# Completion signals for the sample's own key in the decode attention: relu and logit semaphores across PE, Activation and DVE

A Trainium2 kernel in raw Bass, reviewed for correctness before it was run.

## The reference

~~~python
import math
import jax, jax.numpy as jnp
from jax import lax
import numpy as np
D_MODEL = 1024
BATCH = 1
SEQ = 512
DEPTH = 2
DEC_BATCH = 8
DEC_SEQ = 1
PAST_LEN = 2048
PAGE_SIZE = 128
N_MIXERS = 2
N_GMLP = (DEPTH + 1) // 2
N_ATT = DEPTH // 2
CHUNK = 128
GMLP_WIDTH = 2 * D_MODEL
GMLP_GROUPS = 8
GMLP_GROUP_DIM = GMLP_WIDTH // GMLP_GROUPS
N_HEADS = 16
HEAD_DIM = D_MODEL // N_HEADS
N_KV_HEADS = 4
GROUP = N_HEADS // N_KV_HEADS
IDX_HEADS = 8
IDX_DIM = 64
TOPK_MAX = 256
Q_BLOCK = 128
ROPE_THETA = 10000.0
IDX_SCALE = (IDX_DIM ** -0.5) * (IDX_HEADS ** -0.5)
ATT_SIZES = (N_HEADS * HEAD_DIM, N_KV_HEADS * HEAD_DIM, N_KV_HEADS * HEAD_DIM,
             IDX_HEADS * IDX_DIM, IDX_DIM, IDX_HEADS)
ATT_PROJ = sum(ATT_SIZES)
PEER_HEADS = 8
N_KEYS = 128
N_EXPERTS = N_KEYS * N_KEYS
PEER_TOPK = 16
PEER_KEY_DIM = 256
PEER_HALF = PEER_KEY_DIM // 2
PEER_BLOCK = 128
EPS = 1e-6
kernel_name = "gmlp_dsa_peer_hybrid_step"
def _rms(x, g):
    xf = x.astype(jnp.float32)
    y = xf * lax.rsqrt(jnp.mean(xf * xf, axis=-1, keepdims=True) + EPS)
    return (y * g.astype(jnp.float32)).astype(x.dtype)
def _rope(x, pos):
    half = x.shape[-1] // 2
    inv = jnp.exp(-math.log(ROPE_THETA) * jnp.arange(half, dtype=jnp.float32) / half)
    ang = pos.astype(jnp.float32)[:, None] * inv[None, :]
    cos = jnp.cos(ang)[:, None, :]
    sin = jnp.sin(ang)[:, None, :]
    xf = x.astype(jnp.float32)
    x1, x2 = xf[..., :half], xf[..., half:]
    return jnp.concatenate([x1 * cos - x2 * sin, x2 * cos + x1 * sin], axis=-1).astype(x.dtype)
def _gmlp_mix(h, w_in, v_g, w_s, b_s, w_out):
    B, T, _ = h.shape
    uv = h @ w_in
    u, v = uv[..., :GMLP_WIDTH], uv[..., GMLP_WIDTH:]
    v = _rms(v, v_g)
    n_chunks = -(-T // CHUNK)
    pad = n_chunks * CHUNK - T
    vp = jnp.pad(v, ((0, 0), (0, pad), (0, 0))).reshape(B, n_chunks, CHUNK, GMLP_GROUPS, GMLP_GROUP_DIM)
    causal = jnp.tril(jnp.ones((CHUNK, CHUNK), dtype=bool))
    ws = jnp.where(causal, w_s, 0)
    mixed = jnp.einsum('gts,bcsgd->bctgd', ws, vp) + b_s.T[None, None, :, :, None]
    mixed = mixed.reshape(B, n_chunks * CHUNK, GMLP_WIDTH)[:, :T]
    return (u * mixed) @ w_out, v
def _att_project(h, w_in, qn_g, kn_g, ikn_g, pos):
    B, T, _ = h.shape
    p = h @ w_in
    splits = [int(s) for s in np.cumsum(ATT_SIZES)[:-1]]
    q, k, v, qi, ki, wi = jnp.split(p, splits, axis=-1)
    q = _rope(_rms(q.reshape(B, T, N_HEADS, HEAD_DIM), qn_g), pos)
    k = _rope(_rms(k.reshape(B, T, N_KV_HEADS, HEAD_DIM), kn_g), pos)
    v = v.reshape(B, T, N_KV_HEADS, HEAD_DIM)
    qi = _rope(qi.reshape(B, T, IDX_HEADS, IDX_DIM), pos)
    ki = _rope(_rms(ki, ikn_g)[:, :, None, :], pos)[:, :, 0]
    return q, k, v, qi, ki, wi
def _sparse_attend(q, qi, wi, ki_all, q_pos, n_keep, gather_kv):
    B, Tq = q.shape[0], q.shape[1]
    s = jax.nn.relu(jnp.einsum('bthd,bsd->bths', qi, ki_all))
    score = jnp.einsum('bths,bth->bts', s, wi).astype(jnp.float32) * IDX_SCALE
    key_pos = jnp.arange(ki_all.shape[1])
    admissible = key_pos[None, :] <= q_pos[:, None]
    score = jnp.where(admissible[None], score, -jnp.inf)
    _, idx = lax.top_k(score, n_keep)
    sel_ok = idx <= q_pos[None, :, None]
    k_sel, v_sel = gather_kv(idx)
    qg = q.reshape(B, Tq, N_KV_HEADS, GROUP, HEAD_DIM)
    logits = jnp.einsum('bthgd,btnhd->bthgn', qg, k_sel).astype(jnp.float32) * (HEAD_DIM ** -0.5)
    logits = jnp.where(sel_ok[:, :, None, None, :], logits, -jnp.inf)
    prob = jax.nn.softmax(logits, axis=-1).astype(v_sel.dtype)
    o = jnp.einsum('bthgn,btnhd->bthgd', prob, v_sel)
    return o.reshape(B, Tq, N_HEADS * HEAD_DIM)
def _take_rows(a, idx):
    return jax.vmap(lambda ab, ib: ab[ib])(a, idx)
def _att_prompt(h, w_in, qn_g, kn_g, ikn_g, w_out):
    B, S, _ = h.shape
    pos = jnp.arange(S)
    q, k, v, qi, ki, wi = _att_project(h, w_in, qn_g, kn_g, ikn_g, pos)
    n_keep = min(TOPK_MAX, S // 4)
    nb = S // Q_BLOCK
    def gather(idx):
        return _take_rows(k, idx), _take_rows(v, idx)
    def blocks(a):
        return a.reshape((B, nb, Q_BLOCK) + a.shape[2:]).swapaxes(0, 1)
    def one_block(args):
        qb, qib, wib, posb = args
        return _sparse_attend(qb, qib, wib, ki, posb, n_keep, gather)
    o = lax.map(one_block, (blocks(q), blocks(qi), blocks(wi), pos.reshape(nb, Q_BLOCK)))
    o = o.swapaxes(0, 1).reshape(B, S, N_HEADS * HEAD_DIM)
    return o @ w_out, k, v, ki
def _att_sample(h, ck, cv, cik, page_table, w_in, qn_g, kn_g, ikn_g, w_out):
    B, T, _ = h.shape
    pos = PAST_LEN + jnp.arange(T)
    q, k, v, qi, ki, wi = _att_project(h, w_in, qn_g, kn_g, ikn_g, pos)
    n_pages = PAST_LEN // PAGE_SIZE
    ki_past = cik[page_table].reshape(B, n_pages * PAGE_SIZE, IDX_DIM)
    ki_all = jnp.concatenate([ki_past, ki], axis=1)
    n_keep = min(TOPK_MAX, (PAST_LEN + T) // 4)
    def gather(idx):
        is_new = (idx >= PAST_LEN)[..., None, None]
        past = jnp.minimum(idx, PAST_LEN - 1)
        phys = jnp.take_along_axis(page_table, (past // PAGE_SIZE).reshape(B, -1), axis=1).reshape(idx.shape)
        off = past % PAGE_SIZE
        new = jnp.clip(idx - PAST_LEN, 0, T - 1)
        k_sel = jnp.where(is_new, _take_rows(k, new), ck[phys, off])
        v_sel = jnp.where(is_new, _take_rows(v, new), cv[phys, off])
        return k_sel, v_sel
    o = _sparse_attend(q, qi, wi, ki_all, pos, n_keep, gather)
    return o @ w_out, k, v, ki
def _peer(h, w_q, sub_k1, sub_k2, expert_u, expert_v):
    shape = h.shape
    x = h.reshape(-1, D_MODEL)
    n = x.shape[0]
    nb = -(-n // PEER_BLOCK)
    xp = jnp.pad(x, ((0, nb * PEER_BLOCK - n), (0, 0))).reshape(nb, PEER_BLOCK, D_MODEL)
    def one_block(xb):
        q = (xb @ w_q).reshape(PEER_BLOCK, PEER_HEADS, 2, PEER_HALF)
        s1 = jnp.einsum('thd,kd->thk', q[:, :, 0], sub_k1).astype(jnp.float32)
        s2 = jnp.einsum('thd,kd->thk', q[:, :, 1], sub_k2).astype(jnp.float32)
        v1, i1 = lax.top_k(s1, PEER_TOPK)
        v2, i2 = lax.top_k(s2, PEER_TOPK)
        cand = (v1[..., :, None] + v2[..., None, :]).reshape(PEER_BLOCK, PEER_HEADS, PEER_TOPK * PEER_TOPK)
        cand_idx = (i1[..., :, None] * N_KEYS + i2[..., None, :]).reshape(PEER_BLOCK, PEER_HEADS, PEER_TOPK * PEER_TOPK)
        top_s, top_pos = lax.top_k(cand, PEER_TOPK)
        eidx = jnp.take_along_axis(cand_idx, top_pos, axis=-1)
        gate = jax.nn.softmax(top_s, axis=-1)
        u = expert_u[eidx]
        act = jax.nn.gelu(jnp.einsum('thkd,td->thk', u, xb))
        vv = expert_v[eidx]
        return jnp.einsum('thk,thkd->td', (gate * act).astype(vv.dtype), vv)
    y = lax.map(one_block, xp).reshape(-1, D_MODEL)[:n]
    return y.reshape(shape)
def setup_inputs(seed: int = 0) -> dict:
    key = jax.random.key(seed)
    ks = jax.random.split(key, 24)
    n_pages = PAST_LEN // PAGE_SIZE
    n_used = DEC_BATCH * n_pages
    n_pool = (5 * n_used + 3) // 4
    f32 = jnp.float32
    def nrm(k, shape, scale):
        return jax.random.normal(k, shape, f32) * scale
    def gain(k, shape):
        return 1.0 + 0.02 * jax.random.normal(k, shape, f32)
    page_table = jax.random.permutation(ks[0], n_pool)[:n_used].reshape(DEC_BATCH, n_pages).astype(jnp.int32)
    return {
        "x_prompt": nrm(ks[1], (BATCH, SEQ, D_MODEL), 1.0),
        "x_sample": nrm(ks[2], (DEC_BATCH, DEC_SEQ, D_MODEL), 1.0),
        "cache_k": nrm(ks[3], (N_ATT, n_pool, PAGE_SIZE, N_KV_HEADS, HEAD_DIM), 1.0),
        "cache_v": nrm(ks[4], (N_ATT, n_pool, PAGE_SIZE, N_KV_HEADS, HEAD_DIM), 1.0),
        "cache_idx_k": nrm(ks[5], (N_ATT, n_pool, PAGE_SIZE, IDX_DIM), 1.0),
        "page_table": page_table,
        "norm_mix_g": gain(ks[6], (DEPTH, D_MODEL)),
        "norm_ffn_g": gain(ks[7], (DEPTH, D_MODEL)),
        "gmlp_w_in": nrm(ks[8], (N_GMLP, D_MODEL, 2 * GMLP_WIDTH), D_MODEL ** -0.5),
        "gmlp_v_g": gain(ks[9], (N_GMLP, GMLP_WIDTH)),
        "gmlp_w_s": nrm(ks[10], (N_GMLP, GMLP_GROUPS, CHUNK, CHUNK), CHUNK ** -0.5),
        "gmlp_b_s": gain(ks[11], (N_GMLP, GMLP_GROUPS, CHUNK)),
        "gmlp_w_out": nrm(ks[12], (N_GMLP, GMLP_WIDTH, D_MODEL), 0.5 * GMLP_WIDTH ** -0.5),
        "att_w_in": nrm(ks[13], (N_ATT, D_MODEL, ATT_PROJ), D_MODEL ** -0.5),
        "att_q_norm_g": gain(ks[14], (N_ATT, HEAD_DIM)),
        "att_k_norm_g": gain(ks[15], (N_ATT, HEAD_DIM)),
        "att_idx_k_norm_g": gain(ks[16], (N_ATT, IDX_DIM)),
        "att_w_out": nrm(ks[17], (N_ATT, N_HEADS * HEAD_DIM, D_MODEL), (N_HEADS * HEAD_DIM) ** -0.5),
        "peer_w_q": nrm(ks[18], (DEPTH, D_MODEL, PEER_HEADS * PEER_KEY_DIM), D_MODEL ** -0.5),
        "peer_sub_k1": nrm(ks[19], (DEPTH, N_KEYS, PEER_HALF), PEER_HALF ** -0.5),
        "peer_sub_k2": nrm(ks[20], (DEPTH, N_KEYS, PEER_HALF), PEER_HALF ** -0.5),
        "peer_u": nrm(ks[21], (DEPTH, N_EXPERTS, D_MODEL), D_MODEL ** -0.5),
        "peer_v": nrm(ks[22], (DEPTH, N_EXPERTS, D_MODEL), 0.1),
    }
def reference(x_prompt, x_sample, cache_k, cache_v, cache_idx_k, page_table,
              norm_mix_g, norm_ffn_g,
              gmlp_w_in, gmlp_v_g, gmlp_w_s, gmlp_b_s, gmlp_w_out,
              att_w_in, att_q_norm_g, att_k_norm_g, att_idx_k_norm_g, att_w_out,
              peer_w_q, peer_sub_k1, peer_sub_k2, peer_u, peer_v):
    xp, xs = x_prompt, x_sample
    kp_l, vp_l, ip_l, ks_l, vs_l, is_l, cv_l = [], [], [], [], [], [], []
    for layer in range(DEPTH):
        a = layer // N_MIXERS
        hp = _rms(xp, norm_mix_g[layer])
        hs = _rms(xs, norm_mix_g[layer])
        if layer % N_MIXERS == 0:
            op, _ = _gmlp_mix(hp, gmlp_w_in[a], gmlp_v_g[a], gmlp_w_s[a], gmlp_b_s[a], gmlp_w_out[a])
            os_, v_rows = _gmlp_mix(hs, gmlp_w_in[a], gmlp_v_g[a], gmlp_w_s[a], gmlp_b_s[a], gmlp_w_out[a])
            cv_l.append(v_rows)
        else:
            op, kp, vp, ip = _att_prompt(hp, att_w_in[a], att_q_norm_g[a], att_k_norm_g[a],
                                         att_idx_k_norm_g[a], att_w_out[a])
            os_, ksm, vsm, ism = _att_sample(hs, cache_k[a], cache_v[a], cache_idx_k[a], page_table,
                                             att_w_in[a], att_q_norm_g[a], att_k_norm_g[a],
                                             att_idx_k_norm_g[a], att_w_out[a])
            kp_l.append(kp); vp_l.append(vp); ip_l.append(ip)
            ks_l.append(ksm); vs_l.append(vsm); is_l.append(ism)
        xp = xp + op
        xs = xs + os_
        xp = xp + _peer(_rms(xp, norm_ffn_g[layer]), peer_w_q[layer], peer_sub_k1[layer],
                        peer_sub_k2[layer], peer_u[layer], peer_v[layer])
        xs = xs + _peer(_rms(xs, norm_ffn_g[layer]), peer_w_q[layer], peer_sub_k1[layer],
                        peer_sub_k2[layer], peer_u[layer], peer_v[layer])
    new_k_prompt = jnp.stack(kp_l)
    new_v_prompt = jnp.stack(vp_l)
    new_idx_k_prompt = jnp.stack(ip_l)
    new_k_sample = jnp.stack(ks_l)
    new_v_sample = jnp.stack(vs_l)
    new_idx_k_sample = jnp.stack(is_l)
    new_chunk_v_sample = jnp.stack(cv_l)
    return (xp, xs, new_k_prompt, new_v_prompt, new_idx_k_prompt,
            new_k_sample, new_v_sample, new_idx_k_sample, new_chunk_v_sample)
_drawn_inputs = setup_inputs
def setup_inputs(seed=0):
    import zlib
    import numpy as np
    out = dict(_drawn_inputs(seed))
    spreads = {}
    factors = {'norm_ffn_g': 4.304,
     'gmlp_v_g': 2.776,
     'gmlp_b_s': 3.549,
     'att_q_norm_g': 8.0,
     'att_k_norm_g': 2.892}
    for name, (base, spread) in spreads.items():
        noise = np.random.default_rng([zlib.crc32(name.encode()), seed]).standard_normal(out[name].shape)
        drawn = base * np.exp(spread * noise) if base else spread * noise
        out[name] = __import__('jax').numpy.asarray(drawn.astype(out[name].dtype))
    for name, factor in factors.items():
        out[name] = (out[name] * factor).astype(out[name].dtype)
    return out
~~~

## The kernel before

This version failed with a semaphore race:

~~~text
SemaphoreRace: DVE (I-30319) increments semaphore 198:s_relu_done from 8 to 9 and is not ordered after PE (I-12980)'s wait for it >= 8, which can be met by Activation (I-24208) (incremented it to 7), Activation (I-24209) (incremented it to 8) and also by Activation (I-24208) (incremented it to 7) and this update: on hardware the wait may pass after either.
~~~

Parts that the change does not touch are left out, as marked.

~~~python
import math
from contextlib import ExitStack
import numpy as np
import concourse.bass as bass
from concourse import mybir
F32 = mybir.dt.float32
F32R = mybir.dt.float32r
BF16 = mybir.dt.bfloat16
U32 = mybir.dt.uint32
I32 = mybir.dt.int32
ALU = mybir.AluOpType
ACT = mybir.ActivationFunctionType
AX = mybir.AxisListType.X
P = 128
D = 1024
KC = D // P
TP, TS = 512, 8
T = TP + TS
HT = T // 2
NB = 5
BLOCK = [(b * P, P) for b in range(4)] + [(TP, TS)]
EPS = 1e-6
WIDTH = 2 * D
VT = WIDTH // P
GROUPS = 8
NHEAD, NKV, HD, IH = 16, 4, 64, 8
PH, NK, TOPK = 8, 128, 16
HTN = 2 * PH
SLOTS = PH * TOPK
TG = 16
ND = 416
D0 = TP - ND
NSG = D0 // TG
NGR = NSG + 1
NDOT = NGR * TOPK
EDGE = 4
PAIRS = EDGE * TOPK + (TOPK - EDGE) * EDGE
NG = ND // TG
NDB = TP // P
SR = PH * TS
RB = 4
GRP = 8
LOW = -3.0e38
PHASES = [("v_in", VT), ("u_in", VT), ("w_out", VT), ("q0", HTN), ("s0", NK), ("y0", NK),
          ("att", 20), ("ao", 8), ("q1", HTN), ("s1", NK), ("y1", NK)]
BASE = {}
N_SLABS = 0
# ... lines 48 to 50 left out
LEN = dict(PHASES)
DVE_TILES = {}
# ... lines 53 to 56 left out
MIX_AFTER = [[]] * 4 + [[0], [1], [2], [3], [4], [5], [6, 7], [8], [9, 10], [11, 12], [13], [14, 15]]
ACT_TILES = {"s0": 0, "s1": NK}
# ... lines 59 to 64 left out
OUTS = {"yT": (P, KC, T), "chunk_v": (TS, WIDTH), "kT": (HD, NKV, T), "vT": (P, 2, T), "kiT": (HD, T)}
TILES = [("ki", 0), ("wi", 0)] + [("qi", j) for j in range(4)] + [("k", j) for j in range(NKV)] + [
    ("q", j) for j in range(8)] + [("v", j) for j in range(2)]
NORMED = {"ki": 2, "k": 1, "q": 0}
ROPED = {"ki", "k", "q", "qi"}
PAST, PAGES, NPOOL = 2048, 16, 160
SK = PAST + 1
UNIT = 4
NU = PAGES // UNIT
UK = UNIT * P
IDX_SCALE = (HD ** -0.5) * (IH ** -0.5)
KEEP_P, KEEP_S = 128, 256
LANES = P // TS
ITEMS = 4 * NHEAD
DIGITS = 32 // 4 + 3
STEPS = NU * TS
BESIDE = []
# ... lines 82 to 84 left out
TURN_AT = BESIDE[-1][-1] + 3
VALUES_AT = [TURN_AT + 2 + i * 26 // 16 for i in range(16)] + [48 + i for i in range(16)]
OUT = -1.0e30
def build(nc, a, outs, layers=2):
    LAST_L = layers - 1
    stop_slab = N_SLABS if layers == 2 else BASE["att"]
    es = ExitStack()
    with es:
        def sem(name):
            return es.enter_context(nc.semaphore(name))
        START = 16512
# ... lines 96 to 188 left out
        HG = TG // 2
# ... lines 190 to 231 left out
        rinv = take("rinv", [P, 64])
        m8 = take("m8", [P, 3, 8])
        qiM = take("qiM", [P, TS * (HD + 8)])
        assert take.end >= sq_at + 4 * KC * T
# ... lines 236 to 253 left out
        pT_s = again_take("pT_s", [P, PAGES, P])
        take = region(max(after_tiles, again_take.end))
        relu = prob
        idxs = take("idxs", [P, 4, 512])
# ... lines 258 to 281 left out
        qM = take("qM", [P, 2, TS * (P + 16)])
        logits = take("logits", [P, SK])
        h_take = region(h_at)
        relu_s = h_take("relu_s", [HD, SK])
        score = h_take("score", [P, SK])
        behind = h_take("behind", [P, SK])
        wiB = h_take("wiB", [HD, TS, LANES])
        passed = h_take("passed", [P, SK], BF16)
        qown = h_take("qown", [P, 2, P])
        qiown = h_take("qiown", [P, HD])
        tied = at("tied", [P, SK], F32, h_at)
        assert h_take.end <= h_at + 2 * 4 * KC * T
        acc = es.enter_context(nc.psum_tensor("acc", [P, 2, 2, 512], F32))
        misc = es.enter_context(nc.psum_tensor("misc", [P, 4, 512], F32))
        act_d = [nc.dram_tensor(f"act_d{l}", [NK, P, ND], F32).ap() for l in range(2)]
        gate_d = [nc.dram_tensor(f"gate_d{l}", [NG, P, NK, TG], F32).ap() for l in range(2)]
        route_d = [nc.dram_tensor(f"route_d{l}", [D0, 3, PH, TOPK], F32).ap() for l in range(2)]
        raw_loaded = [sem(f"raw_loaded{r}") for r in range(4)]
        hi_done, lo_done, slab_done = sem("hi_done"), sem("lo_done"), sem("slab_done")
        acc_free_dve, acc_free_act = sem("acc_free_dve"), sem("acc_free_act")
        loaded, x_loaded = sem("loaded"), sem("x_loaded")
        sq_done, sumsq_done, ms_done = sem("sq_done"), sem("sumsq_done"), sem("ms_done")
        rms_done, rstd_done, hf_done = sem("rms_done"), sem("rstd_done"), sem("hf_done")
        h_hi_done, h_lo_even, h_lo_odd = sem("h_hi_done"), sem("h_lo_even"), sem("h_lo_odd")
        vtr_done, vtok_done = sem("vtr_done"), sem("vtok_done")
        vss_done, vms_done, vrms_done = sem("vss_done"), sem("vms_done"), sem("vrms_done")
        vrstd_done, vnorm_done = sem("vrstd_done"), sem("vnorm_done")
        mix_done, mix_added, g_done = sem("mix_done"), sem("mix_added"), sem("g_done")
        g_hi_done, g_lo_done = sem("g_hi_done"), sem("g_lo_done")
        subk_loaded = sem("subk_loaded")
        score_done, score_taken = sem("score_done"), sem("score_taken")
        dve_step, act_step = sem("dve_step"), sem("act_step")
        gate_exp_in, gate_exp_done = sem("gate_exp_in"), sem("gate_exp_done")
        route_done, routeT_done = sem("route_done"), sem("routeT_done")
        slotT_done, hot_done, gate_mm = sem("slotT_done"), sem("hot_done"), sem("gate_mm")
        gate_taken = sem("gate_taken")
        gate_stored = [sem(f"gate_stored{r}") for r in range(2)]
        act_stored = [sem(f"act_stored{r}") for r in range(2)]
        group_loaded = [sem(f"group_loaded{r}") for r in range(2)]
        y_mult, y_hi_done, y_lo_done = sem("y_mult"), sem("y_hi_done"), sem("y_lo_done")
        qS_done, s_sc_done, s_sc_taken = sem("qS_done"), sem("s_sc_done"), sem("s_sc_taken")
        s_gate_in, s_gate_done, expertS_done = sem("s_gate_in"), sem("s_gate_done"), sem("expertS_done")
        route_stored, routeP_loaded, expertP_done = sem("route_stored"), sem("routeP_loaded"), sem("expertP_done")
        hS_done, h_rows_done = sem("hS_done"), sem("h_rows_done")
        rows_loaded = [sem(f"rows_loaded{r}") for r in range(RB)]
        rows_used, dot_act_done, weights_done = sem("rows_used"), sem("dot_act_done"), sem("weights_done")
        v_out_done, s_y_done, s_y_added = sem("v_out_done"), sem("s_y_done"), sem("s_y_added")
        first_loaded = sem("first_loaded")
        stored = sem("stored")
        att_loaded, sqh_done, traw_done = sem("att_loaded"), sem("sqh_done"), sem("traw_done")
        hs_done, hs_taken, rot_done = sem("hs_done"), sem("hs_taken"), sem("rot_done")
        rms_h_done, rope_done = sem("rms_h_done"), sem("rope_done")
        qM_ready, sel_ready = sem("qM_ready"), sem("sel_ready")
        prep_done, prep_taken = sem("prep_done"), sem("prep_taken")
        idx_done, relu_done, idx_added = sem("idx_done"), sem("relu_done"), sem("idx_added")
        unit_loaded = [sem(f"unit_loaded{r}") for r in range(4)]
        unit_used = sem("unit_used")
        s_new_done, s_relu_done = sem("s_new_done"), sem("s_relu_done")
        own_ready = sem("own_ready")
        s_score_done, s_score_taken = sem("s_score_done"), sem("s_score_taken")
        s_log_taken = sem("s_log_taken")
        log_done, log_taken, nmx_done = sem("log_done"), sem("log_taken"), sem("nmx_done")
        exp_done, ptr_done, pT_done, pv_done = sem("exp_done"), sem("ptr_done"), sem("pT_done"), sem("pv_done")
        o_done, oT_done, oT_hi, oT_lo = sem("o_done"), sem("oT_done"), sem("oT_hi"), sem("oT_lo")
        hit_ready, behind_loaded = sem("hit_ready"), sem("behind_loaded")
        digit_done = sem("digit_done")
        s_max_done, s_exp_done, s_prob_done = sem("s_max_done"), sem("s_exp_done"), sem("s_prob_done")
        s_ptr_done, s_pT_done = sem("s_ptr_done"), sem("s_pT_done")
        s_pv_done, oS_done = sem("s_pv_done"), sem("oS_done")
        kv_out = sem("kv_out")
        vout = sem("vout")
        dest = {"ki": lambda j: kiT[:], "wi": lambda j: wiT[:], "qi": lambda j: qiT[:, j, :],
                "k": lambda j: kT2[:, j, :], "v": lambda j: vA[:, j, :], "q": lambda j: qA[:, j, :]}
        oS_tok_done, oS_turned = sem("oS_tok_done"), sem("oS_turned")
        ra_done, ra_used, rrms_done, rrms_used = sem("ra_done"), sem("ra_used"), sem("rrms_done"), sem("rrms_used")
        block = es.enter_context(nc.Block())
        STEPS_OF = [((b + 1) * P - max(b * P, D0)) // HG for b in range(NDB)]
        STEP0 = [sum(STEPS_OF[:b]) for b in range(NDB)]
        ROUTE_SLABS = [20, 16, 16, 16]
        SLAB0 = [sum(ROUTE_SLABS[:b]) + STEP0[b] for b in range(NDB)]
        S_DONE = sum(ROUTE_SLABS) + sum(STEPS_OF)
        OPS = 2 * NDOT
        WINDOW_DOTS = 12
        STEP_DOTS = [[1] * 4, [1] * 4 + [0, 0] + [2, 1, 2, 1, 2, 2, 1, 2, 1, 2]]
        at_slab = []
        for b in range(NDB):
            lead = 5 if b == 0 else 3
            at_slab += [SLAB0[b] + lead + i * (ROUTE_SLABS[b] - lead - 1) // WINDOW_DOTS for i in range(WINDOW_DOTS)]
            for r, n in enumerate(STEP_DOTS[b > 0]):
                at_slab += [SLAB0[b] + ROUTE_SLABS[b] + r] * n
        at_slab += [NK + i for i in range(NDOT)]
        FETCH_AT = [n - 2 for n in at_slab]
        assert len(FETCH_AT) == OPS
        N_CONST = 10
        N_ATT = 13
        @block.sync
        def _(sp):
            def load(n, r):
                sp.dma_start(raw[r][:], a["slabs"][n].rearrange("p (c m) -> p c m", c=KC)).then_inc(
                    raw_loaded[r], 16)
            sp.dma_start(x[:], a["xT"]).then_inc(x_loaded, 16)
            for r in range(4):
                load(r, r)
            def next_load(q, r):
# ... lines 386 to 438 left out
            if layers == 2:
# ... lines 440 to 444 left out
                load_unit(0, 6)
                with sp.Fori(1, NU, 1) as u:
                    for b in range(0, TS, 2):
                        load_unit(u, b)
                with sp.Fori(0, TS, 1) as b:
                    for u in range(NU):
                        sp.wait_ge(unit_used, b * NU + (STEPS + u + 1))
                        for j in range(UNIT):
                            sp.dma_start(unit[u][:, j, 0:2 * P],
# ... lines 454 to 457 left out
        def _(pe):
# ... lines 459 to 557 left out
            def peer(l):
# ... lines 559 to 609 left out
                for b, (t0, w) in enumerate(BLOCK[:NDB]):
                    B = l * NDB + b
# ... lines 612 to 661 left out
            def attention():
# ... lines 663 to 711 left out
                              kT2[p0:p0 + HD, h // 4, 0:(b + 1) * P], start=True, stop=True).then_inc(log_done, 1)
                pe.wait_ge(qM_ready, 1)
                for k in range(STEPS):
                    u, b = divmod(k, TS)
                    r = b % 4
                    if k < IH:
                        for i in range(3):
                            index_of(3 * k + i)
                    if b == 0 and u >= 2:
                        pe.wait_ge(s_relu_done, 2 * (u - 1))
                        pe.wait_ge(s_log_taken, u - 1)
                    pe.wait_ge(unit_loaded[r], 16 * UNIT * (2 * u + b // 4 + 1))
                    for half in range(2):
                        rows = slice(half * HD, (half + 1) * HD)
                        pe.matmul((acc[0:HD, 1, u % 2, 0:UK // 2] if half == 0 else misc[0:HD, u % 2, 0:UK // 2]
                                   ).rearrange("p (j x) -> p j x", j=UNIT),
                                  qiM[rows, b * HD:(b + 1) * HD], unit[r][rows, :, 2 * P:2 * P + HD],
                                  start=b == 0, stop=b == TS - 1)
                    for p in range(2):
                        last = pe.matmul(misc[:, 2 + u % 2, :].rearrange("p (j x) -> p j x", j=UNIT),
                                         qM[:, p, b * P:(b + 1) * P], unit[r][:, :, p * P:(p + 1) * P],
                                         start=b == 0 and p == 0, stop=b == TS - 1 and p == 1)
                    last.then_inc(unit_used, 1)
                    if k == IH + 1:
                        pe.wait_ge(relu_done, 3 * IH)
                        for j in range(2):
                            for t in range(4):
                                last = pe.transpose(acc[:, 0, j, t * P:(t + 1) * P], vA[:, j, t * P:(t + 1) * P], ident[:])
                        last.then_inc(prep_done, 1)
                    if k == IH + 5:
                        pe.wait_ge(prep_taken, 2)
                        for j in range(2):
                            last = pe.transpose(acc[0:TS, 0, 0, j * P:(j + 1) * P], vA[:, j, TP:T], ident[:])
                        last.then_inc(prep_done, 1)
                pe.wait_ge(s_relu_done, 2 * (NU - 1))
                pe.wait_ge(s_log_taken, NU - 1)
                pe.wait_ge(own_ready, 3)
                pe.matmul(acc[0:HD, 1, 0, 0:TS], qiown[0:HD, :],
                          kiT[0:HD, TP:T], start=True, stop=True)
                for p in range(2):
                    last = pe.matmul(misc[:, 2, 0:TS], qown[:, p, :],
                                     knew[:, p, :], start=p == 0, stop=p == 1)
                last.then_inc(s_new_done, 1)
                for u in range(NU + 1):
                    n = UK if u < NU else 1
                    pe.wait_ge(s_relu_done, 2 * (NU - 1) if u == 0 else 2 * NU if u < NU else 2 * NU + 1)
                    if u == 1:
                        pe.wait_ge(prep_taken, 3)
                        log_of(0)
                        log_of(1)
                    if u >= 2:
                        pe.wait_ge(s_score_taken, u - 1)
                    pe.matmul(misc[:, u % 2, 0:n], wiB[:].rearrange("p b j -> p (b j)"),
                              relu_s[:, u * UK:u * UK + n], start=True, stop=True).then_inc(s_score_done, 1)
                pe.wait_ge(s_log_taken, NU + 1)
                def digit_of(k):
                    pe.wait_ge(hit_ready, k + 1)
                    pe.matmul(misc[:, 3, 0:1], lane_sum[:], hit[:], start=True, stop=True).then_inc(digit_done, 1)
                def turn_logits(k):
                    if k == 0:
                        pe.wait_ge(s_prob_done, 2)
                    if k >= 2:
                        pe.wait_ge(s_pT_done, k - 1)
                    if k < NU:
                        for j in range(UNIT):
                            g = k * UNIT + j
                            last = pe.transpose(misc[:, 2 + k % 2, j * P:(j + 1) * P], logits[:, g * P:(g + 1) * P],
                                                ident[:])
                    else:
                        last = pe.transpose(misc[0:TS, 2, 0:P], pnew[:], ident[:])
                    last.then_inc(s_ptr_done, 1)
                def s_values(k):
                    b, u = divmod(k, NU)
                    if k == 0:
                        pe.wait_ge(s_pT_done, NU + 1)
                    out = misc[b % 4 * 32:b % 4 * 32 + 32, 2, b // 4 * 2 * P:(b // 4 + 1) * 2 * P]
                    rows = slice(b // 2 * 32, b // 2 * 32 + 32)
                    pe.wait_ge(unit_loaded[u], 16 * UNIT * (2 * NU + b + 1))
                    for j in range(UNIT):
                        last = pe.matmul(out, pT_s[:, u * UNIT + j, rows], unit[u][:, j, 0:2 * P],
                                         start=u == 0 and j == 0, stop=False)
                    last.then_inc(unit_used, 1)
                    if u == NU - 1:
                        last = pe.matmul(out, pnewT[:, rows], v_tok[0:TS, 4, :], start=False, stop=True)
                        if b == TS - 1:
                            last.then_inc(s_pv_done, 1)
                def turn(i):
                    p, h = divmod(i, NHEAD)
                    b = 3 - p
                    pe.wait_ge(exp_done, i + 1)
                    if i >= 2:
                        pe.wait_ge(pT_done, i - 1)
                    if p and h in (1, 2):
                        pe.wait_ge(oT_lo, 2 * p)
                    for k in range(b + 1):
                        last = pe.transpose(acc[:, 1, i % 2, k * P:(k + 1) * P], prob[i % 4][:, k * P:(k + 1) * P],
                                            ident[:])
                    last.then_inc(ptr_done, 1)
                def pv(i):
                    b, h = 3 - i // NHEAD, i % NHEAD
# ... lines 812 to 826 left out
                def beside(i):
# ... lines 828 to 833 left out
                    if 3 <= i < ITEMS + 3:
                        pv(i - 3)
                pe.wait_ge(s_score_taken, NU + 1)
                for k in range(DIGITS):
                    digit_of(k)
                    for i in BESIDE[k]:
                        beside(i)
                for i in range(BESIDE[-1][-1] + 1, ITEMS + 4):
                    if TURN_AT <= i < TURN_AT + 3:
                        for k in range(2 * (i - TURN_AT), min(2 * (i - TURN_AT) + 2, NU + 1)):
                            turn_logits(k)
                    beside(i)
# ... lines 846 to 865 left out
        def _(act):
# ... lines 867 to 928 left out
            for b, (t0, w) in enumerate(BLOCK):
                if b:
                    act.wait_ge(vss_done, b)
                act.activation(junk[0:w, :], vtok[0:w, b, :], ACT.Square, accum_out=vss[0:w, b:b + 1]).then_inc(
                    vss_done, 1)
            act.wait_ge(vms_done, 2)
# ... lines 935 to 954 left out
            def peer(l):
# ... lines 956 to 978 left out
                J = NK // GRP
# ... lines 980 to 1000 left out
                for b, (t0, w) in enumerate(BLOCK[:NDB]):
                    B = l * NDB + b
# ... lines 1003 to 1021 left out
                    act.wait_ge(routeT_done, B + 1)
                    lo = max(t0, D0)
                    act.activation(idxT[:, :, lo - D0:t0 + P - D0],
                                   misc[:, 2, 0:2 * P].rearrange("p (k t) -> p k t", k=2)[:, :, lo - t0:P],
# ... lines 1026 to 1075 left out
            def attention():
# ... lines 1077 to 1110 left out
                def take_products(u, n):
                    keys = relu_s[:, u * UK:u * UK + n].rearrange("p (j h x) -> p j h x", j=UNIT, h=2)
                    act.activation(keys[:, :, 0], acc[0:HD, 1, u % 2, 0:UK // 2].rearrange(
                        "p (j x) -> p j x", j=UNIT), ACT.Relu).then_inc(s_relu_done, 1)
                    act.activation(keys[:, :, 1], misc[0:HD, u % 2, 0:UK // 2].rearrange(
                        "p (j x) -> p j x", j=UNIT), ACT.Relu).then_inc(s_relu_done, 1)
                    act.activation(logits[:, u * UK:u * UK + n], misc[:, 2 + (u % 2), 0:n], ACT.Copy).then_inc(
                        s_log_taken, 1)
                act.wait_ge(slab_done, base + 20)
                act.dma_start(behind[:], a["behind"].partition_broadcast(P)).then_inc(behind_loaded, 16)
                for k in range(STEPS):
# ... lines 1122 to 1138 left out
                    if k % 2 == 0 and 2 <= k and k + 3 < STEPS:
                        load_unit(k + 3)
                for u in range(NU + 1):
                    n = UK if u < NU else 1
                    act.wait_ge(s_score_done, u + 1)
                    act.activation(score[:, u * UK:u * UK + n], misc[:, u % 2, 0:n], ACT.Copy).then_inc(s_score_taken, 1)
                def exp_logits():
                    act.wait_ge(s_max_done, 1)
                    act.activation(logits[:], logits[:], ACT.Exp, bias=smx[:, 1:2], scale=HD ** -0.5,
                                   accum_out=smx[:, 2:3]).then_inc(s_exp_done, 1)
                def take_turned_logits(k):
                    act.wait_ge(s_ptr_done, k + 1)
                    if k < NU:
                        act.activation(pT_s[:, 4 * k:4 * k + 4, :], misc[:, 2 + k % 2, :].rearrange(
                            "p (k t) -> p k t", t=P), ACT.Copy).then_inc(s_pT_done, 1)
                    else:
                        act.activation(pnewT[:], misc[0:TS, 2, 0:P], ACT.Copy).then_inc(s_pT_done, 1)
                def exp_of(i):
# ... lines 1157 to 1159 left out
                    act.activation(prob[i % 4][:, 0:n], prob[i % 4][:, 0:n], ACT.Exp, bias=nmx[:, i:i + 1],
                                   scale=HD ** -0.5, accum_out=psums[:, i:i + 1]).then_inc(exp_done, 1)
                def take_turned(i):
                    b = 3 - i // NHEAD
# ... lines 1164 to 1168 left out
                for i in range(ITEMS + 4):
                    if i == BESIDE[-1][0]:
                        exp_logits()
                    if TURN_AT <= i < TURN_AT + 3:
                        for k in range(2 * (i - TURN_AT), min(2 * (i - TURN_AT) + 2, NU + 1)):
                            take_turned_logits(k)
                    if i >= NHEAD + 3 and (i - 3) % NHEAD == 0:
# ... lines 1176 to 1212 left out
        def _(dve):
# ... lines 1214 to 1295 left out
            def top16(values, scratch, w, best, where, n, between):
                for k in range(n):
                    dve.max(best(k)[:, 0:8], values(k)).then_inc(dve_step, step.up())
                dve.wait_ge(dve_step, step.at)
                between()
# ... lines 1301 to 1305 left out
                for k in range(n):
                    dve.max(best(k)[:, 8:16], scratch(k)).then_inc(dve_step, step.up())
                dve.wait_ge(dve_step, step.at)
                between()
# ... lines 1310 to 1313 left out
            def chosen(w, heads, values, scratch, kv, ki, kf, sums, sums2, tv, tp, td, rw, rwf, place, pick, out,
# ... lines 1315 to 1337 left out
                dve.scalar_tensor_tensor(rwf[0:w, 3], rwf[0:w, 1], float(-(TOPK - EDGE)), rwf[0:w, 0], ALU.add,
                                         ALU.max).then_inc(dve_step, step.up())
                dve.wait_ge(dve_step, step.at)
                dve.tensor_copy(place[0:w, 0], rwf[0:w, 3]).then_inc(dve_step, step.up())
# ... lines 1342 to 1346 left out
                dve.scalar_tensor_tensor(place[0:w, 1], rwf[0:w, 1], float(-EDGE * (TOPK - EDGE)), rwf[0:w, 0], ALU.add,
                                         ALU.max).then_inc(dve_step, step.up())
                dve.wait_ge(dve_step, step.at)
                between()
# ... lines 1351 to 1373 left out
            def routing(l, b, between):
                B = l * NDB + b
# ... lines 1376 to 1400 left out
            def dot(l, i):
# ... lines 1402 to 1408 left out
                dve.tensor_tensor_reduce(out=row, in0=acc[0:n, 1], in1=row, scale=1.0, scalar=0.0, op0=ALU.mult,
                                         op1=ALU.add, accum_out=dots[0:n, g, k:k + 1]).then_inc(rows_used, 1)
                if k == 2 and g + 1 < NGR:
                    group_rows(l, g + 1)
# ... lines 1413 to 1442 left out
            def peer(l):
# ... lines 1444 to 1457 left out
                for b in range(NDB):
                    B = l * NDB + b
# ... lines 1460 to 1476 left out
                    for r in range(STEPS_OF[b]):
                        for _ in range(STEP_DOTS[b > 0][r]):
                            next_dot()
                        half = H0 + STEP0[b] + r
                        one_hots(half, max(b * P, D0) - D0 + r * HG, r % 2, half < 2)
                W0 = l * NK
                J = NK // GRP
# ... lines 1484 to 1530 left out
            def attention():
# ... lines 1532 to 1617 left out
                def biased(i):
# ... lines 1619 to 1623 left out
                    dve.tensor_tensor_reduce(out=prob[i % 4][:, 0:n], in0=acc[:, 0, i % 2, 0:n], in1=idxs[:, b, 0:n],
                                             scale=1.0, scalar=LOW, op0=ALU.add, op1=ALU.max,
                                             accum_out=mx[:, i:i + 1]).then_inc(log_taken, 1)
                    dve.wait_ge(log_taken, i + 1)
                    dve.tensor_scalar(nmx[:, i:i + 1], mx[:, i:i + 1], -(HD ** -0.5), None, ALU.mult).then_inc(
# ... lines 1629 to 1656 left out
                def trials(values, at_least, wanted, k):
                    ordered(dve.tensor_scalar(passed[:], values, at_least, 0.0, ALU.is_ge, ALU.add,
                                              accum_out=count[:]))
                    dve.tensor_scalar(hit[:], count[:], wanted, None, ALU.is_ge).then_inc(hit_ready, 1)
                    if k:
# ... lines 1662 to 1664 left out
                def search():
                    dve.memset(bits[:], 0).then_inc(dve_step, step.up())
                    dve.memset(cutoff[:, 1:2], 0.0).then_inc(dve_step, step.up())
                    dve.wait_ge(dve_step, step.at)
                    dve.wait_ge(s_score_taken, NU + 1)
                    for k in range(8):
                        ordered(dve.tensor_tensor(trial[:], bits[:], lanes[:, k:k + 1], ALU.bitwise_or))
# ... lines 1672 to 1687 left out
                    ordered(dve.tensor_scalar(score[:], score[:], cutoff[:, 0:1], 0.0, ALU.is_gt, ALU.add,
                                              accum_out=count[:]))
                    ordered(dve.tensor_scalar(need[:], count[:], -1.0, float(KEEP_S), ALU.mult, ALU.add))
                    for k in range(3):
                        ordered(dve.tensor_tensor(limit[:].bitcast(F32), cutoff[:, 1:2], lane_step[:, k:k + 1],
                                                  ALU.add))
                        trials(tied[:], limit[:].bitcast(F32), need[:], 8 + k)
                        ordered(dve.scalar_tensor_tensor(cutoff[:, 1:2], misc[:, 3, 0:1], float(LANES ** (2 - k)),
                                                         cutoff[:, 1:2], ALU.mult, ALU.add))
                    ordered(dve.scalar_tensor_tensor(score[:], tied[:], cutoff[:, 1:2], score[:], ALU.is_ge, ALU.add))
                    ordered(dve.tensor_scalar(score[:], score[:], 0.0, OUT, ALU.is_equal, ALU.mult))
                for i in range(3 * IH):
                    b, h = 1 + i // IH, i % IH
                    n = (b + 1) * P
                    dve.wait_ge(relu_done, i + 1)
                    if h:
                        dve.wait_ge(idx_added, i)
                        dve.scalar_tensor_tensor(idxs[:, b, 0:n], relu[i % 2][:, 0:n], wi_tok[:, b, h:h + 1],
                                                 idxs[:, b, 0:n], ALU.mult, ALU.add).then_inc(idx_added, 1)
                    else:
                        dve.tensor_scalar(idxs[:, b, 0:n], relu[i % 2][:, 0:n], wi_tok[:, b, h:h + 1], None,
                                          ALU.mult).then_inc(idx_added, 1)
                dve.wait_ge(idx_added, 3 * IH)
                for b in range(1, 4):
                    diagonal = idxs[:, b, b * P:(b + 1) * P]
                    dve.tensor_tensor(diagonal, diagonal, cbias[:], ALU.add).then_inc(dve_step, step.up())
                dve.wait_ge(dve_step, step.at)
                for _ in range(KEEP_P // 8):
                    for b in range(1, 4):
                        dve.max(m8[:, b - 1, :], idxs[:, b, 0:(b + 1) * P]).then_inc(dve_step, step.up())
                    dve.wait_ge(dve_step, step.at)
                    for b in range(1, 4):
                        keys = idxs[:, b, 0:(b + 1) * P]
                        dve.match_replace(keys, m8[:, b - 1, :], keys, LOW).then_inc(dve_step, step.up())
                    dve.wait_ge(dve_step, step.at)
                for b in range(1, 4):
                    keys = idxs[:, b, 0:(b + 1) * P]
                    dve.tensor_scalar(keys, keys, LOW, OUT, ALU.not_equal, ALU.mult).then_inc(dve_step, step.up())
                dve.tensor_copy(idxs[:, 0, 0:P], cbias[:]).then_inc(dve_step, step.up())
                dve.wait_ge(dve_step, step.at)
                dve.tensor_copy(qiown[0:HD].rearrange("p (b w) -> p b w", w=IH),
                                diag(qiM[0:HD], HD + 8)[:, :, 0:IH]).then_inc(own_ready, 1)
                for p in range(2):
                    dve.tensor_copy(qown[:, p, :].rearrange("p (b w) -> p b w", w=NHEAD),
                                    diag(qM[:, p, :], P + 16)[:, :, 0:NHEAD]).then_inc(own_ready, 1)
                dve.wait_ge(s_new_done, 1)
                dve.tensor_tensor_reduce(out=m8[0:HD, 0, :], in0=acc[0:HD, 1, 0, 0:TS], in1=e64[:], scale=1.0, scalar=0.0,
                                         op0=ALU.mult, op1=ALU.add, accum_out=m8[0:HD, 1, 0:1]).then_inc(
                    dve_step, step.up())
                dve.tensor_tensor_reduce(out=m8[:, 2, :], in0=misc[:, 2, 0:TS], in1=e8[:], scale=1.0, scalar=0.0,
                                         op0=ALU.mult, op1=ALU.add, accum_out=logits[:, PAST:SK]).then_inc(s_log_taken, 1)
                dve.wait_ge(dve_step, step.at)
                dve.tensor_scalar(relu_s[:, PAST:SK], m8[0:HD, 1, 0:1], 0.0, None, ALU.max).then_inc(s_relu_done, 1)
                search()
                dve.wait_ge(s_log_taken, NU + 1)
                dve.tensor_tensor_reduce(out=logits[:], in0=logits[:], in1=score[:], scale=1.0, scalar=LOW,
                                         op0=ALU.add, op1=ALU.max, accum_out=smx[:, 0:1]).then_inc(
                    dve_step, step.up())
                dve.wait_ge(dve_step, step.at)
                dve.tensor_scalar(smx[:, 1:2], smx[:, 0:1], -(HD ** -0.5), None, ALU.mult).then_inc(s_max_done, 1)
                for i in BESIDE[-1]:
                    beside(i)
                dve.wait_ge(s_exp_done, 1)
                dve.reciprocal(smx[:, 3:4], smx[:, 2:3]).then_inc(dve_step, step.up())
                dve.wait_ge(dve_step, step.at)
                dve.tensor_scalar(logits[:], logits[:], smx[:, 3:4], None, ALU.mult).then_inc(s_prob_done, 1)
                dve.wait_ge(s_prob_done, 1)
                dve.tensor_scalar(pnew[:], e8[:], logits[:, PAST:SK], None, ALU.mult).then_inc(s_prob_done, 1)
                for i in range(BESIDE[-1][-1] + 1, ITEMS + 4):
                    beside(i)
                dve.wait_ge(oS_done, 1)
                dve.tensor_tensor(h_lo[:, :, TP:T], oS[:], h_hi[:, :, TP:T].bitcast(F32), ALU.subtract).then_inc(
                    oS_done, 1)
                for m in range(8):
                    dve.wait_ge(slab_done, BASE["ao"] + m + 1)
                    dve.tensor_tensor(halves(x[:, m, :]), halves(x[:, m, :]), acc[:, m % 2, :, 0:HT], ALU.add).then_inc(
                        acc_free_dve, 1)
                dve.wait_ge(acc_free_dve, DVE_TILES["ao"] + 8 + 2)
            n_traw = [0]
            peer(0)
            if layers == 2:
                dve.wait_ge(acc_free_dve, DVE_TILES["att"] + 2)
                norm(2)
                attention()
                norm(3)
                peer(1)
        @block.gpsimd
        def _(pool):
            def split(q, r):
                pool.wait_ge(hi_done, q * 4 + (r + 1))
                pool.tensor_tensor(w_lo[r][:], raw[r][:], w_hi[r][:].bitcast(F32), ALU.subtract).then_inc(
                    lo_done, 1)
            def ahead(q, r, last=False):
                if not last:
                    split(q + 1 if r >= 2 else q, (r + 2) % 4)
            def plain(q0, count):
                with pool.Fori(q0, q0 + count, 1) as q:
                    for r in range(4):
# ... lines 1786 to 1886 left out
def rotary():
    f = np.float32
    half = HD // 2
    inv = np.exp(f(-math.log(10000.0)) * np.arange(half, dtype=f) / f(half)).astype(f)
    pos = np.concatenate([np.arange(TP), np.full(TS, PAST)]).astype(f)
    ang = (pos[None, :] * inv[:, None]).astype(f)
    swap = np.zeros((P, P), f)
    for m in range(P):
        swap[m ^ half, m] = -1.0 if m % HD < half else 1.0
    return np.tile(np.cos(ang), (4, 1)).astype(f), np.tile(np.sin(ang), (4, 1)).astype(f), swap
def layout(i, layers=2):
# ... lines 1898 to 1913 left out
    arrays = {
# ... lines 1915 to 1927 left out
        "sel_t": np.tile(np.eye(TS, dtype=f), (PH, 1)),
        "sel_p": np.tile(np.eye(TG, dtype=f), (PH, 1)),
# ... lines 1930 to 1933 left out
    if layers == 2:
        cos, sin, swap = rotary()
        g = np.stack([np.tile(np.asarray(i[n])[0], 2) for n in ("att_q_norm_g", "att_k_norm_g", "att_idx_k_norm_g")], 1)
# ... lines 1937 to 1946 left out
        arrays |= {
# ... lines 1948 to 1951 left out
            "sel8": np.tile(np.eye(IH, dtype=f), (1, TS)),
            "e64": np.kron(np.eye(TS, dtype=f), np.ones((IH, 1), f)),
            "e8": own.astype(f), "lanes": lanes, "behind": np.arange(SK, 0, -1).astype(f),
            "lane_step": (lane[:, None] * LANES ** np.arange(2, -1, -1)).astype(f),
            "lane_sum": (own[:, lane_sample] & (lane > 0)[:, None]).astype(f),
# ... lines 1957 to 1962 left out
def kernel(**inputs):
# ... lines 1964 to 1967 left out
    a = {n: nc.dram_tensor(f"{n}_in", v.shape, mybir.dt.from_np(v.dtype), kind="ExternalInput").ap()
         for n, v in arrays.items()}
    outs = {n: nc.dram_tensor(f"{n}_out", s, F32, kind="ExternalOutput").ap() for n, s in OUTS.items()}
# ... lines 1971 to 1979 left out
~~~

## The change

The new token's index product and logit are produced by DVE, while the products of the 2048 cached keys are taken by Activation. The change gives DVE's two own-key results their own semaphore, `own_done`, so that `s_relu_done` and `s_log_taken` are raised by Activation alone. PE waits for both Activation's relu count and `own_done` before the last score matmul. Its wait before the digit search is lowered to Activation's logit count.

~~~diff
--- before.py
+++ after.py
@@ -336,9 +336,9 @@
         idx_done, relu_done, idx_added = sem("idx_done"), sem("relu_done"), sem("idx_added")
         unit_loaded = [sem(f"unit_loaded{r}") for r in range(4)]
         unit_used = sem("unit_used")
         s_new_done, s_relu_done = sem("s_new_done"), sem("s_relu_done")
-        own_ready = sem("own_ready")
+        own_ready, own_done = sem("own_ready"), sem("own_done")
         s_score_done, s_score_taken = sem("s_score_done"), sem("s_score_taken")
         s_log_taken = sem("s_log_taken")
         log_done, log_taken, nmx_done = sem("log_done"), sem("log_taken"), sem("nmx_done")
         exp_done, ptr_done, pT_done, pv_done = sem("exp_done"), sem("ptr_done"), sem("pT_done"), sem("pv_done")
@@ -753,18 +753,20 @@
                                      knew[:, p, :], start=p == 0, stop=p == 1)
                 last.then_inc(s_new_done, 1)
                 for u in range(NU + 1):
                     n = UK if u < NU else 1
-                    pe.wait_ge(s_relu_done, 2 * (NU - 1) if u == 0 else 2 * NU if u < NU else 2 * NU + 1)
+                    pe.wait_ge(s_relu_done, 2 * (NU - 1) if u == 0 else 2 * NU)
+                    if u == NU:
+                        pe.wait_ge(own_done, 2)
                     if u == 1:
                         pe.wait_ge(prep_taken, 3)
                         log_of(0)
                         log_of(1)
                     if u >= 2:
                         pe.wait_ge(s_score_taken, u - 1)
                     pe.matmul(misc[:, u % 2, 0:n], wiB[:].rearrange("p b j -> p (b j)"),
                               relu_s[:, u * UK:u * UK + n], start=True, stop=True).then_inc(s_score_done, 1)
-                pe.wait_ge(s_log_taken, NU + 1)
+                pe.wait_ge(s_log_taken, NU)
                 def digit_of(k):
                     pe.wait_ge(hit_ready, k + 1)
                     pe.matmul(misc[:, 3, 0:1], lane_sum[:], hit[:], start=True, stop=True).then_inc(digit_done, 1)
                 def turn_logits(k):
@@ -1734,11 +1736,11 @@
                 dve.tensor_tensor_reduce(out=m8[0:HD, 0, :], in0=acc[0:HD, 1, 0, 0:TS], in1=e64[:], scale=1.0, scalar=0.0,
                                          op0=ALU.mult, op1=ALU.add, accum_out=m8[0:HD, 1, 0:1]).then_inc(
                     dve_step, step.up())
                 dve.tensor_tensor_reduce(out=m8[:, 2, :], in0=misc[:, 2, 0:TS], in1=e8[:], scale=1.0, scalar=0.0,
-                                         op0=ALU.mult, op1=ALU.add, accum_out=logits[:, PAST:SK]).then_inc(s_log_taken, 1)
+                                         op0=ALU.mult, op1=ALU.add, accum_out=logits[:, PAST:SK]).then_inc(own_done, 1)
                 dve.wait_ge(dve_step, step.at)
-                dve.tensor_scalar(relu_s[:, PAST:SK], m8[0:HD, 1, 0:1], 0.0, None, ALU.max).then_inc(s_relu_done, 1)
+                dve.tensor_scalar(relu_s[:, PAST:SK], m8[0:HD, 1, 0:1], 0.0, None, ALU.max).then_inc(own_done, 1)
                 search()
                 dve.wait_ge(s_log_taken, NU + 1)
                 dve.tensor_tensor_reduce(out=logits[:], in0=logits[:], in1=score[:], scale=1.0, scalar=LOW,
                                          op0=ALU.add, op1=ALU.max, accum_out=smx[:, 0:1]).then_inc(
~~~

## The check

The check is the build for the chip, then a run in the instruction-level simulator with its race detector on. The run must end, and the outputs must be finite and agree with the reference within bounds. The ways it can end:

A. it passes
B. a data race: two accesses to the same memory (SBUF, PSUM or DRAM) that nothing orders, a PSUM bank conflict among them
C. a semaphore race: a wait that different increments can meet, or an increment or clear that is not ordered with a wait and can change what the wait sees
D. deadlock or hang: instructions wait on each other for ever, whether the build finds the cycle, the simulator stops, or the run times out
E. NaN or inf turns up in an output or on the way
F. wrong values: finite, but they differ from the reference by more than the check allows
G. a read of memory that was never written or still holds another tile's data, or an access out of bounds
H. the build refuses the kernel: no space, an operand or instruction that the hardware rules do not allow, or a check of the builder such as low-precision accumulation
I. the chip stops the program with an error

## The review, before the run

Constants: `PAGES = 16`, `UNIT = 4`, so `NU = 4`, `NU + 1 = 5`, and `STEPS = 32`.

**`s_relu_done`.** Only `take_products` on Activation raises it now, twice per unit, so it ends at 8. This agrees with the earlier message, in which Activation brought it to 8 and DVE to 9. PE waits for `2 * (u - 1)`, 6 and 8. One in-order engine raises it, so no mixture of increments can meet a wait early. The reported race is closed.

**`own_done`.** It starts at 0 and DVE raises it twice: at the `accum_out=logits[:, PAST:SK]` reduce and at the `relu_s[:, PAST:SK]` write. PE's only wait is for 2, the full total, at `u == NU`. That orders the one-column read of `relu_s` after its write. DVE reaches these instructions after `s_new_done`, which PE raises before the score loop, so there is no cycle here. Safe.

**PE's wait `pe.wait_ge(s_log_taken, NU)`.** It asks for 4, and Activation supplies 4. Activation's last read of `misc[:, 3]` (u = 3) is therefore done before `digit_of` writes that bank. DVE's read of `misc[:, 2, 0:TS]` is covered by `own_done` >= 2. `acc[0:HD, 1, 0]` is read by DVE's first reduce. DVE waits for that through `dve_step` before the relu write, so `own_done` covers it for the later `turn` writes.

**`s_log_taken` on DVE.** This place deserves the least trust. Increments after the change:
- Activation: `act.activation(logits[:, u * UK:u * UK + n], ...).then_inc(s_log_taken, 1)`, once per `take_products`. The same function raises `s_relu_done` twice, and 8 relu increments mean four calls, hence 4 here.
- DVE: formerly one from the own-key reduce, now moved to `own_done`.

The total is 4. After `search()`, however, DVE still executes `dve.wait_ge(s_log_taken, NU + 1)`, which asks for 5. The diff shows this line as unchanged context. No other increment is visible, and an extra one in the omitted lines would have upset the old total of 5.

**Trace to that point.** Activation copies five score pieces, so `s_score_taken` reaches 5 and `search()` starts. PE answers each `hit_ready` with `digit_done`, so the 11 digit rounds can finish. DVE then stops at >= 5 with the semaphore at 4.

`s_max_done` is never raised, so Activation stops in `exp_logits()`. `s_prob_done` stays at 0, so PE cannot pass `turn_logits(0)`, if it has not already stopped for a `log_taken`-driven step. Nothing downstream can raise `s_log_taken`. The stall is permanent and does not depend on timing.

**What the line should have said.** `s_log_taken` >= `NU` would cover Activation's columns, and `own_done` DVE's own accumulator column. The program does not get as far as any hazard there.

**Other checks.**
- Semaphore budget: `s_relu_done` is number 198 and about 34 named semaphores follow it. The extra one stays below the 256 per core that the Trainium skill's overview page gives.
- Shapes, dtypes, layouts and arithmetic are untouched by the diff.
- Uninitialised reads: `logits[:, PAST:SK]` and `relu_s[:, PAST:SK]` are still written before use.
- An earlier failure would need a different race between the old report and the end of `search()`. Among the semaphores visible there, `s_score_done`, `s_score_taken`, `hit_ready` and `digit_done` each have one incrementing engine.

Chances: A 2%, B 3%, C 5%, D 87%, E 0.5%, F 1%, G 0.5%, H 0.5%, I 0.5%.

Forecast: D

## The result

The version deadlocked.

~~~text
DeadlockException: Deadlock detected!
simulate(): machine quiescent with 11 timeline(s) still parked — deadlock:
  core 0 I-13213: parked on SemWait { wait: SyncWait { sync_type: semaphore, id: 209, ant_name: Some("pT_done"), wait_mode: sem_ge_imm, wait_value: Some(14), wait_reg: None }, receive_overhead_ns: 12 }
  core 0 I-24290: parked on DeviceAcquire { device: Engine { engine: Activation, component: WAIT_STAGE }, role: OTHER, parts: DeviceParts { mask: 65535, mode: 0 } }
  core 0 I-24290: parked on SemWait { wait: SyncWait { sync_type: semaphore, id: 218, ant_name: Some("s_max_done"), wait_mode: sem_ge_imm, wait_value: Some(1), wait_reg: None }, receive_overhead_ns: 8 }
  core 0 I-24292: parked on DeviceAcquire { device: Engine { engine: Activation, component: WAIT_STAGE }, role: OTHER, parts: DeviceParts { mask: 65535, mode: 0 } }
  core 0 I-30612: parked on SemWait { wait: SyncWait { sync_type: semaphore, id: 203, ant_name: Some("s_log_taken"), wait_mode: sem_ge_imm, wait_value: Some(5), wait_reg: None }, receive_overhead_ns: 7 }
  core 0 I-30614: parked on DeviceAcquire { device: Engine { engine: DVE, component: WAIT_STAGE }, role: OTHER, parts: DeviceParts { mask: 65535, mode: 0 } }
  core 0 I-30616: parked on DeviceAcquire { device: Engine { engine: DVE, component: WAIT_STAGE }, role: OTHER, parts: DeviceParts { mask: 65535, mode: 0 } }
  core 0 I-35918: parked on SemWait { wait: SyncWait { sync_type: semaphore, id: 104, ant_name: Some("hi_done"), wait_mode: sem_ge_reg, wait_value: None, wait_reg: Some("Pool_tmp_35915") }, receive_overhead_ns: 35 }
  core 0 I-35920: parked on DeviceAcquire { device: Engine { engine: Pool, component: WAIT_STAGE }, role: OTHER, parts: DeviceParts { mask: 65535, mode: 0 } }
  core 0 I-37573: parked on SemWait { wait: SyncWait { sync_type: semaphore, id: 196, ant_name: Some("unit_used"), wait_mode: sem_ge_reg, wait_value: None, wait_reg: Some("SP_tmp_1736") }, receive_overhead_ns: 0 }
  core 0 I-38290: parked on DeviceAcquire { device: Engine { engine: DVE, component: WAIT_STAGE }, role: OTHER, parts: DeviceParts { mask: 65535, mode: 0 } }
  The program has branches, so an instruction said to be still to come may never run.
  Core 0: DVE is stuck at I-30612 (CustomDveAnt, kernel.py:1745): s_log_taken (Sem203) is 4 and must be >= 5. Everything found on this core that adds to it has run; ACT I-24211 (Activation, kernel.py:1119) is the last in program order.
[cut]
~~~

## The repair

A later version passed the same check. Against the failing version:

~~~diff
--- before.py
+++ after.py
@@ -1735,19 +1735,20 @@
                 dve.wait_ge(s_new_done, 1)
                 dve.tensor_tensor_reduce(out=m8[0:HD, 0, :], in0=acc[0:HD, 1, 0, 0:TS], in1=e64[:], scale=1.0, scalar=0.0,
                                          op0=ALU.mult, op1=ALU.add, accum_out=m8[0:HD, 1, 0:1]).then_inc(
                     dve_step, step.up())
                 dve.tensor_tensor_reduce(out=m8[:, 2, :], in0=misc[:, 2, 0:TS], in1=e8[:], scale=1.0, scalar=0.0,
                                          op0=ALU.mult, op1=ALU.add, accum_out=logits[:, PAST:SK]).then_inc(own_done, 1)
                 dve.wait_ge(dve_step, step.at)
                 dve.tensor_scalar(relu_s[:, PAST:SK], m8[0:HD, 1, 0:1], 0.0, None, ALU.max).then_inc(own_done, 1)
                 search()
-                dve.wait_ge(s_log_taken, NU + 1)
+                dve.wait_ge(s_log_taken, NU)
+                dve.wait_ge(own_done, 2)
                 dve.tensor_tensor_reduce(out=logits[:], in0=logits[:], in1=score[:], scale=1.0, scalar=LOW,
                                          op0=ALU.add, op1=ALU.max, accum_out=smx[:, 0:1]).then_inc(
                     dve_step, step.up())
                 dve.wait_ge(dve_step, step.at)
                 dve.tensor_scalar(smx[:, 1:2], smx[:, 0:1], -(HD ** -0.5), None, ALU.mult).then_inc(s_max_done, 1)
                 for i in BESIDE[-1]:
                     beside(i)
                 dve.wait_ge(s_exp_done, 1)
                 dve.reciprocal(smx[:, 3:4], smx[:, 2:3]).then_inc(dve_step, step.up())
~~~

## Why

**The fault.** The change moved an increment from one semaphore to another but left one wait counting on it. DVE's own-key reduce, which writes `accum_out=logits[:, PAST:SK]`, used to end in `.then_inc(s_log_taken, 1)` and now ends in `.then_inc(own_done, 1)`. PE's wait was lowered to match, to `pe.wait_ge(s_log_taken, NU)`. The DVE wait after `search()` was not lowered: `dve.wait_ge(s_log_taken, NU + 1)`.

**The arithmetic.** `NU` is `PAGES // UNIT` = 16 // 4 = 4. Activation's `take_products` raises `s_log_taken` once per call and `s_relu_done` twice. The earlier report has Activation bringing `s_relu_done` to 8, which is four calls. So `s_log_taken` ends at 4, and DVE asks for 5. The message says the same: DVE is stuck because `s_log_taken` "is 4 and must be >= 5", and everything found that adds to it has run.

**How the rest stops.** In DVE's code the wait stands after `search()` and before the reduce over `logits[:]`. The increment of `s_max_done` follows that reduce, so it never runs.

Activation calls `exp_logits()` when `i == BESIDE[-1][0]`, and its first line is `act.wait_ge(s_max_done, 1)`. This is the parked wait on `s_max_done` >= 1. In Activation's code it stands after the last `s_log_taken` increment, so Activation holds back nothing that DVE needs. DVE waits for an increment that does not exist; Activation waits for DVE.

The parked wait on `pT_done` >= 14 fits PE's `pv`, whose wait is in lines left out. `take_turned` on Activation is the likely source of that semaphore, but its increment is in lines left out too. The wait on `unit_used` fits SP's second loop, whose later steps need the increments of PE's `s_values`. Pool's wait on `hi_done` is also parked; the lines that raise `hi_done` are left out. None of these adds to `s_log_taken`.

**The repair.** `dve.wait_ge(s_log_taken, NU)` removes the deadlock: it asks for 4, which Activation supplies, and so covers Activation's columns of `logits`.

`dve.wait_ge(own_done, 2)` restores the part of the old wait that covered DVE's own write of `logits[:, PAST:SK]`. Both `own_done` increments stand before `search()` in DVE's code, so this wait can be met. It plays no part in ending the deadlock. The order it states also seems to hold already: `search()` waits for `s_score_taken` >= 5, and PE issues the fifth score matmul only after `pe.wait_ge(own_done, 2)`. A version with only the first line was not run.

The two lines together cure the fault rather than silence the check. Every write of `logits` that the reduce reads is still covered by a wait, and the repaired version passed, outputs included.

**Not settled.** The original race report named only `s_relu_done`. The evidence does not show that moving the `s_log_taken` increment was needed at all. Leaving that increment and both `NU + 1` waits as they were, and splitting only the relu count, was not run.

## On a chip

It would also hang a chip: the simulator found no further increment of `s_log_taken` on the core, and the printed code shows none, so the wait cannot be met at any timing. The Trainium skill's page on debugging hangs names unsatisfiable semaphore waits as one cause of kernel-level hangs; no chip run is shown.

## The review in hindsight

The forecast was right. The deciding step was to list every increment of `s_log_taken` after the change and compare the total with every remaining wait, including the one shown only as context: "The total is 4. After `search()`, however, DVE still executes `dve.wait_ge(s_log_taken, NU + 1)`, which asks for 5." The use of the earlier report (Activation brings `s_relu_done` to 8, two per call, so four calls) stood in for call sites that are left out.

The review's remedy, `NU` for Activation's columns and `own_done` for DVE's own column, is what the repair does.

One detail downstream was off. The review had PE stopping at `turn_logits(0)` or at a "`log_taken`-driven step". The run shows a wait on `pT_done` >= 14. `pv` holds such a wait, and once Activation stands in `exp_logits()` it can reach no further `take_turned` call. `TURN_AT` also lies three items past the last entry of `BESIDE[-1]`, so `turn_logits(0)` comes later. This changes nothing in the verdict.

## What to carry to other kernels

When an increment moves from one semaphore to another, list every wait on the old semaphore on every engine and recount the total it can still reach. A wait above that total hangs at any timing, and it may stand in lines that the diff shows only as context. When such a wait is lowered, ask which writes the old count covered, and wait on the new semaphore for those that have moved to it.
